# A change to a kernel

A Trainium2 kernel in Tile. Each change is traced through the code before it is run; then its result is given, and at the end why.

## The inputs

From the reference program:

~~~python
D_MODEL = 1024
BATCH = 1
SEQ = 2048
DEPTH = 2
GRID_W = 64
CHUNK = 128
Q_BLOCK = 128
D_A = D_MODEL // 2
H_A = 8
HD_A = D_A // H_A
D_B = D_MODEL // 2
HEAD_DIM = 64
H_B = D_B // HEAD_DIM
KV_HEADS = 2
Q_PER_KV = H_B // KV_HEADS
D_KV = KV_HEADS * HEAD_DIM
ROPE_AXIS_DIM = HEAD_DIM // 2
ROPE_THETA = 10000.0
EPS = 1e-6
SPLITS = (D_A, D_A, D_A, D_B, D_KV, D_KV, D_B)
D_IN = sum(SPLITS)
D_MIX = D_A + D_B
kernel_name = "hybrid_gmlp_axial_gqa_encoder"
_drawn_inputs = setup_inputs
def setup_inputs(seed: int = 0) -> dict:
    key = jax.random.key(seed)
    ks = jax.random.split(key, 12)
    f32 = jnp.float32
    x = jax.random.normal(ks[0], (BATCH, SEQ, D_MODEL), f32)
    w_in = jax.random.normal(ks[1], (DEPTH, D_MODEL, D_IN), f32) * D_MODEL ** -0.5
    w_out = jax.random.normal(ks[2], (DEPTH, D_MIX, D_MODEL), f32) * D_MIX ** -0.5
    pre_g = 1.0 + 0.05 * jax.random.normal(ks[3], (DEPTH, D_MODEL), f32)
    post_g = 1.0 + 0.05 * jax.random.normal(ks[4], (DEPTH, D_MODEL), f32)
    ln_a_g = 1.0 + 0.05 * jax.random.normal(ks[5], (DEPTH, D_A), f32)
    ln_a_b = 0.02 * jax.random.normal(ks[6], (DEPTH, D_A), f32)
    spatial_w = jax.random.normal(ks[7], (DEPTH, H_A, CHUNK, CHUNK), f32) * CHUNK ** -0.5
    spatial_b = 1.0 + 0.05 * jax.random.normal(ks[8], (DEPTH, H_A, CHUNK), f32)
    q_norm_g = 1.0 + 0.05 * jax.random.normal(ks[9], (DEPTH, HEAD_DIM), f32)
    k_norm_g = 1.0 + 0.05 * jax.random.normal(ks[10], (DEPTH, HEAD_DIM), f32)
    return {"x": x, "w_in": w_in, "w_out": w_out, "pre_g": pre_g, "post_g": post_g,
            "ln_a_g": ln_a_g, "ln_a_b": ln_a_b, "spatial_w": spatial_w, "spatial_b": spatial_b,
            "q_norm_g": q_norm_g, "k_norm_g": k_norm_g}
def setup_inputs(seed=0):
    import zlib
    import numpy as np
    out = dict(_drawn_inputs(seed))
    spreads = {}
    factors = {'ln_a_b': 3.579, 'q_norm_g': 8.0, 'k_norm_g': 8.0}
    for name, (base, spread) in spreads.items():
        noise = np.random.default_rng([zlib.crc32(name.encode()), seed]).standard_normal(out[name].shape)
        drawn = base * np.exp(spread * noise) if base else spread * noise
        out[name] = __import__('jax').numpy.asarray(drawn.astype(out[name].dtype))
    for name, factor in factors.items():
        out[name] = (out[name] * factor).astype(out[name].dtype)
    return out
~~~

## The kernel

This version passes the check below. Parts that the changes do not touch are left out, as marked.

~~~python
from contextlib import ExitStack
import concourse.bass as bass
import concourse.tile as tile
from concourse import bass_utils, mybir
from concourse.bass import ds, ts
from concourse.masks import make_identity
from concourse._compat import with_exitstack
F32 = mybir.dt.float32
F32R = mybir.dt.float32r
F16 = mybir.dt.float16
I32 = mybir.dt.int32
AF = mybir.ActivationFunctionType
# ... lines 13 to 16 left out
P = 128
D = 1024
ND = D // P
GRP = 512
TPG = GRP // P
NH = 8
HD = 64
NKV = 2
EPS = 1e-6
WB = 256
C_U, C_VA, C_GA, C_Q, C_K, C_GB = 0, 512, 1024, 1536, 2048, 2304
# ... lines 28 to 33 left out
def encoder(ctx: ExitStack, tc, x, w_in, w_out, pre_g, post_g, ln_a_g, ln_a_b,
            spatial_w, spatial_b, q_norm_g, k_norm_g, rope, out):
    nc = tc.nc
    S = x.shape[1]
    DEPTH = w_in.shape[0]
    NT = S // P
    NG = S // GRP
    HN = 2
    HALF = min(2, NG)
    const = ctx.enter_context(tc.tile_pool(name="const", bufs=1))
# ... lines 44 to 47 left out
    lay = ctx.enter_context(tc.tile_pool(name="lay", bufs=1))
    small = ctx.enter_context(tc.tile_pool(name="small", bufs=2))
    psum = ctx.enter_context(tc.tile_pool(name="psum", bufs=1, space=PSUM))
    dram = ctx.enter_context(tc.tile_pool(name="dram", bufs=1, space=DRAM))
    def big_t(shape, name, dt=F32R):
        return big.tile(shape, dt, name=name, tag="big")
    def w_t(shape, name, dt=F32R):
        return wp.tile(shape, dt, name=name, tag="w")
    def f_t(name, n=GRP, dt=F32):
        return fp.tile([P, n], dt, name=name, tag="f")
    def row_t(name, shape=(P, D), dt=F32):
        return rowp.tile(list(shape), dt, name=name, tag="row")
    def ps_t(name):
        return psum.tile([P, GRP], F32, name=name, tag="ps", bufs=7)
# ... lines 62 to 69 left out
    PE, ACT, DVE, POOL = Pinned(nc.tensor), Pinned(nc.scalar), Pinned(nc.vector), Pinned(nc.gpsimd)
    ident = const.tile([P, P], F32, name="ident")
    make_identity(nc, ident)
# ... lines 73 to 75 left out
    nc.vector.tensor_tensor(two, ident[:, 0:32], ident[:, 32:64], ALU.add)
    nc.vector.tensor_tensor(two, two, ident[:, 64:96], ALU.add)
    nc.vector.tensor_tensor(two, two, ident[:, 96:P], ALU.add)
# ... lines 79 to 81 left out
    ws_d = dram.tile([P, 2, NH * P], F32, name="ws_d")
    xn_d = [[dram.tile([P, D], F32, name=f"xn_{l}_{t}") for t in range(NT)] for l in range(DEPTH - 1)]
    q_d = [dram.tile([NH, 2, HD, GRP], F16, name=f"q_d{g}") for g in range(NG)]
    m_d = [dram.tile([NH, 2, GRP], F16, name=f"m_d{g}") for g in range(NG)]
    gb_d = [dram.tile([P, TPG, NH * HD], F32, name=f"gb_d{g}") for g in range(NG)]
    y_d = [dram.tile([P, ND, 2, GRP], F32, name=f"y_d{g}") for g in range(NG)]
# ... lines 88 to 94 left out
    def rsqrt_steps(ms, n, tag, v):
        y = small.tile([P, n], F32, name="rs_y", tag=f"rs_y{tag}")
        t = small.tile([P, n], F32, name="rs_t", tag=f"rs_t{tag}")
        steps = [lambda: v.tensor_scalar(y.bitcast(I32), ms.bitcast(I32), -0.5, RSQRT_MAGIC, ALU.mult, ALU.add)]
        for _ in range(3):
            steps += [lambda: v.tensor_tensor(t, y, y, ALU.mult),
                      lambda: v.scalar_tensor_tensor(t, t, -0.5, ms, ALU.mult, ALU.mult),
                      lambda: v.scalar_tensor_tensor(y, t, 1.5, y, ALU.add, ALU.mult)]
        return y, steps
    def rsqrt_row_steps(ss, z, tag, v):
        m = small.tile([P, 1], F32, name="rs_m", tag=f"rs_m{tag}")
        t = small.tile([P, 1], F32, name="rs_t", tag=f"rs_t{tag}")
        steps = [lambda: v.tensor_scalar(m, ss[:, 0:1], ss[:, 1:2], D * EPS, ALU.add, ALU.add),
                 lambda: v.tensor_scalar(z.bitcast(I32), m.bitcast(I32), -0.5, RSQRT_MAGIC, ALU.mult, ALU.add)]
        for c in (-3.0, -12.0, -768.0):
            steps += [lambda: v.tensor_scalar(t, z, z, m, ALU.mult, ALU.mult),
                      lambda c=c: v.tensor_scalar(z, t, c, z, ALU.add, ALU.mult)]
        return steps
    def rsqrt(ms, n, tag):
        y, steps = rsqrt_steps(ms, n, tag, nc.vector)
        for f in steps:
            f()
        return y
    class Obj:
        pass
    class Background:
# ... lines 121 to 123 left out
        def add(self, delay, f):
            self.jobs.append((self.now + delay, f))
            self.jobs.sort(key=lambda j: j[0])
        def tick(self):
            self.now += 1
            for _ in range(2):
                if self.jobs and self.jobs[0][0] <= self.now:
                    self.jobs.pop(0)[1]()
        def flush(self):
            while self.jobs:
                self.jobs.pop(0)[1]()
    sums = psum.tile([P, GRP], F32, name="sums")
    bg = Background()
    PASSES = ((0, 0), (0, 1), (1, 0))
    class Project:
# ... lines 139 to 146 left out
        def begin(self):
            self.w_kv = self.split_w(self.load_w([C_K]), 2)
        def gains(self):
            l = self.l
            self.two = lay.tile([P, 32], F32, name="two_v")
            self.gain_q = lay.tile([P, 2, HD], F32, name="gain_q")
            self.gain_k = lay.tile([P, 2, HD], F32, name="gain_k")
            for gain, src in ((self.gain_k, k_norm_g), (self.gain_q, q_norm_g)):
                nc.sync.dma_start(gain[:, 0, :], src[l].partition_broadcast(P))
                gv = gain[:, 1, :].rearrange("p (a h i) -> p a h i", a=2, h=2)
                sv = src[l].rearrange("(a h i) -> a h i", a=2, h=2)
                for h in range(2):
                    nc.sync.dma_start(gv[:, :, h, :], sv[:, 1 - h, :].partition_broadcast(P))
            top = small.tile([P, 2], F32, name="g_top")
            e = small.tile([P, 1], F32, name="g_exp")
            inv = small.tile([P, 1], F32, name="g_inv")
# ... lines 163 to 168 left out
            nc.vector.tensor_scalar(inv.bitcast(I32), ei, -1.0, float(254 << 23), ALU.mult, ALU.add)
            nc.vector.tensor_scalar(self.gain_k, self.gain_k, inv, None, ALU.mult)
            nc.vector.tensor_scalar(self.gain_q, self.gain_q, e, HD ** -0.5, ALU.mult, ALU.mult)
        def spatial_weights(self):
            l = self.l
            self.lng = lay.tile([P, 4], F32, name="lng")
            nc.sync.dma_start(self.lng, ln_a_g[l].rearrange("(t p) -> p t", p=P))
            self.zbias = lay.tile([P, 4, P], F32, name="zbias")
            wsT = row_t("wsT")
            for hf in range(2):
                raw = f_t("fa")
                nc.sync.dma_start(raw.rearrange("p (g j) -> p g j", g=4),
                                  spatial_w[l, 4 * hf:4 * hf + 4].rearrange("g i j -> i g j"))
                hi = f_t("fh", dt=F32R)
                lo = f_t("fl", dt=F32R)
                def t(hf=hf, raw=raw, hi=hi, lo=lo):
                    ps = ps_t("pt")
                    for g in range(4):
                        PE.transpose(ps[:, g * P:(g + 1) * P], raw[:, g * P:(g + 1) * P], ident)
                    sl = slice(hf * GRP, (hf + 1) * GRP)
                    nc.vector.tensor_copy(wsT[:, sl], ps)
                    nc.scalar.copy(hi, wsT[:, sl])
                    nc.gpsimd.tensor_tensor(lo, wsT[:, sl], hi.bitcast(F32), ALU.subtract)
                    nc.sync.dma_start(ws_d[:, 0, sl], hi.bitcast(F32))
                    nc.sync.dma_start(ws_d[:, 1, sl], lo.bitcast(F32))
                bg.add(WS_DELAY + 2 * hf, t)
            lnb = f_t("fb")
            nc.sync.dma_start(lnb, ln_a_b[l].partition_broadcast(P))
            sb = row_t("sb_row", (1, D))
            nc.sync.dma_start(sb, spatial_b[l:l + 1].rearrange("o g i -> o (g i)"))
            for c in range(4):
                def b(c=c):
                    ps = ps_t("pt")
                    PE.matmul(ps[:, 0:2 * P], lnb[:, c * P:(c + 1) * P], wsT[:, 2 * c * P:(2 * c + 2) * P],
                              start=True, stop=False)
                    PE.matmul(ps[:, 0:2 * P], ones1, sb[:, 2 * c * P:(2 * c + 2) * P], start=False, stop=True)
                    nc.vector.tensor_copy(self.zbias[0:HD, c, :], ps[0:HD, 0:P])
                    nc.vector.tensor_copy(self.zbias[HD:P, c, :], ps[HD:P, P:2 * P])
                bg.add(WS_DELAY + 8 + 2 * c, b)
        def load_w(self, cols):
            raw = w_t([P, ND, WB], "w_raw", F32)
            n = WB // len(cols)
            for i, c in enumerate(cols):
                nc.sync.dma_start(raw[:, :, i * n:(i + 1) * n],
                                  w_in[self.l, :, c:c + n].rearrange("(d p) e -> p d e", p=P))
            return raw
        def split_w(self, raw, n=4):
            hi = w_t([P, ND, WB], "w_hi")
            lo = w_t([P, ND, WB], "w_lo")
            for d in range(0, ND, n):
                sl = slice(d, d + n)
# ... lines 220 to 225 stand in the diff
            act, dve = (ACT, DVE) if tail else (nc.scalar, nc.vector)
            def prep(j):
                def f():
                    done = self.l > 0 and g < HN
                    src = h_d[g * TPG + j] if done else x_src(self.l, g * TPG + j)
                    if done:
                        xs[j] = xt = [f_t("x_h") for _ in range(2)]
                        for i in range(2):
                            nc.sync.dma_start(xt[i], src[:, i * GRP:(i + 1) * GRP])
                        return
                    row = row_t("x_t")
                    xs[j] = xt = [row[:, 0:GRP], row[:, GRP:D]]
                    nc.sync.dma_start(row, src)
                    if self.g_row is None:
                        self.norm_row()
                    junk = ps_t("sq")
                    parts = small.tile([P, 2], F32, name="ss_x", bufs=4)
                    for i in range(2):
                        nc.scalar.activation(junk, xt[i], AF.Square, accum_out=parts[:, i:i + 1])
                    z = small.tile([P, 1], F32, name="rs_x", bufs=4)
                    for f in rsqrt_row_steps(parts, z, "x", nc.vector):
                        f()
                    for i in range(2):
                        nc.vector.scalar_tensor_tensor(xt[i], xt[i], z, self.g_row[:, i * GRP:(i + 1) * GRP],
                                                       ALU.mult, ALU.mult)
                return f
            def trans(j, q):
                def f():
                    ps = ps_t("pt").rearrange("p (d t) -> p d t", d=4)
                    for d in range(4):
                        PE.transpose(ps[:, d, :], xs[j][q][:, d * P:(d + 1) * P], ident)
                    sl = slice(j * P, (j + 1) * P)
                    act.copy(hT[q][:, 0, :, sl], ps)
                    dve.tensor_tensor(hT[q][:, 1, :, sl], ps, hT[q].bitcast(F32)[:, 0, :, sl], ALU.subtract)
                return f
            return hT, [prep(j) for j in range(TPG)], [trans(j, q) for j in range(TPG) for q in range(2)]
        def proj_tok(self, hT, j, w, ps=None, c0=0):
            if ps is None:
                ps = ps_t("pp")
            n = 0
            for a, b in PASSES:
                for d in range(ND):
                    PE.matmul(ps[:, c0:c0 + WB], hT[d // 4][:, a, d % 4, j * P:(j + 1) * P], w[b][:, d, :],
                              start=(n == 0), stop=(n == 3 * ND - 1))
# ... lines 270 to 275 stand in the diff
            for a, b in PASSES:
                for d in range(ND):
                    PE.matmul(ps, w[b][:, d, c0:c0 + P], hT[d // 4][:, a, d % 4, :],
                              start=(n == 0), stop=(n == 3 * ND - 1))
                    n += 1
                    if n % 4 == 0:
                        bg.tick()
            return ps
        def rope_rows(self, g, gain):
            cs = f_t("fa").rearrange("p (t a d) -> p t a d", t=TPG, a=2)
            nc.sync.dma_start(cs.rearrange("p t a d -> p t (a d)"),
                              rope[g * GRP:(g + 1) * GRP, :].rearrange("(t p) e -> p t e", p=P))
# ... lines 288 to 311 stand in the diff
        def banked(self, hT, w):
            banks = []
            for i in range(TPG // 2):
                ps = self.proj_tok(hT, 2 * i, w)
                banks.append(self.proj_tok(hT, 2 * i + 1, w, ps, WB))
            return banks
        def do_kv(self, g, banks):
            k_st, k_lo, v32, _ = self.kv
            b4 = [ps.rearrange("p (t h d) -> p t h d", t=2, d=HD) for ps in banks]
            for i, ps in enumerate(b4):
                t = g * TPG + 2 * i
                nc.scalar.copy(v32[:, t:t + 2], ps[:, :, 2:4])
            krs = self.norm_rope([ps[:, :, 0:2] for ps in b4], NKV, self.rope_rows(g, self.gain_k))
            for i, kr in enumerate(krs):
                kk = f_t("kk").rearrange("p (n a d) -> p n a d", a=2, d=HD)
                for j in range(2):
                    nc.scalar.copy(kk[:, NKV * j:NKV * (j + 1)], kr[:, j].unsqueeze(2).broadcast_to([P, NKV, 2, HD]))
                    def trans(t=g * TPG + 2 * i + j, j=j, kk=kk):
                        pk = ps_t("pt")
                        for k in range(NKV):
                            PE.transpose(pk[:, k * P:(k + 1) * P], kk[:, NKV * j + k], ident)
                        pk = pk[:, 0:NKV * P].rearrange("p (k s) -> p k s", k=NKV)
                        tt = slice(t * P, (t + 1) * P)
# ... lines 335 to 349 stand in the diff
                    nc.vector.tensor_tensor(lo, ps, hi, ALU.subtract)
                    for a, part in enumerate((hi, lo)):
                        for h in range(2):
# ... lines 353 to 359 stand in the diff
            for j, v in enumerate(vs):
                st = small.tile([P, 6], F32, name="st_v")
                nc.vector.bn_stats(st, v)
                nc.vector.bn_aggr(mv[:, j], st)
            nc.vector.tensor_scalar_add(ms, mv[:, :, 1], EPS)
            rs = rsqrt(ms, TPG, "v")
            for j, vh in enumerate(vs):
                nc.vector.tensor_scalar(vh, vh, mv[:, j, 0:1], rs[:, j:j + 1], ALU.subtract, ALU.mult)
                s = Obj()
                def split(s=s, vh=vh):
                    s.hi = f_t("fh", dt=F32R)
                    s.lo = f_t("fl", dt=F32R)
                    nc.scalar.copy(s.hi, vh)
                    nc.gpsimd.tensor_tensor(s.lo, vh, s.hi.bitcast(F32), ALU.subtract)
                def mix(c, s=s, j=j):
                    if c == 0:
                        s.zt = f_t("fb").rearrange("p (c i) -> p c i", c=4)
                    pz = ps_t("pt")
                    cs, gs = slice(c * P, (c + 1) * P), slice(2 * c * P, (2 * c + 2) * P)
                    PE.matmul(pz[:, 0:WB], s.hi[:, cs], ws[0][:, gs], start=True, stop=False)
                    PE.matmul(pz[:, 0:WB], s.hi[:, cs], ws[1][:, gs], start=False, stop=False)
                    PE.matmul(pz[:, 0:WB], s.lo[:, cs], ws[0][:, gs], start=False, stop=True)
                    for h in range(2):
                        r = slice(h * HD, (h + 1) * HD)
                        nc.vector.scalar_tensor_tensor(s.zt[r, c, :], pz[r, h * P:(h + 1) * P],
                                                       self.lng[r, c:c + 1], self.zbias[r, c, :],
                                                       ALU.mult, ALU.add)
                    if c == 3:
                        nc.sync.dma_start(z_d[g][:, :, j * P:(j + 1) * P], s.zt)
                bg.add(1 + 5 * j, split)
                for c in range(4):
                    bg.add(VA_DELAY + 5 * j + c, lambda c=c, mix=mix: mix(c))
        def do_gate(self, g, c, pg, pu):
            z = f_t("fb")
            nc.sync.dma_start(z, z_d[g][:, c, :])
            th = f_t("fa")
            nc.scalar.activation(th, pg, AF.Tanh, scale=0.5)
            nc.vector.scalar_tensor_tensor(th, th, 1.0, pg, ALU.add, ALU.mult)
            nc.vector.tensor_tensor(th, pu, th, ALU.mult)
            nc.vector.scalar_tensor_tensor(th, th, 0.5, z, ALU.mult, ALU.mult)
            hi = f_t("fh", dt=F32R)
            lo = f_t("fl", dt=F32R)
            nc.scalar.copy(hi, th)
            nc.gpsimd.tensor_tensor(lo, th, hi.bitcast(F32), ALU.subtract)
            nc.sync.dma_start(y_d[g][:, c, 0], hi.bitcast(F32))
            nc.sync.dma_start(y_d[g][:, c, 1], lo.bitcast(F32))
        def do_gb(self, g, banks, b):
            for i, ps in enumerate(banks):
                th = f_t("fa")
                nc.scalar.activation(th, ps, AF.Tanh, scale=0.5)
                nc.vector.scalar_tensor_tensor(th, th, 1.0, ps, ALU.add, ALU.mult)
                nc.sync.dma_start(gb_d[g][:, 2 * i:2 * i + 2, b * WB:(b + 1) * WB],
                                  th.rearrange("p (t e) -> p t e", t=2))
        def scale_v(self):
            v32, v16 = self.kv[2:]
            top = small.tile([P, 2], F32, name="v_top")
            row = small.tile([1, 1], F32, name="v_row")
            e = small.tile([P, 1], F32, name="v_exp")
            nc.vector.tensor_reduce(top[:, 0:1], v32.rearrange("p t k d -> p (t k d)"), AX.X, ALU.max)
            nc.vector.tensor_reduce(top[:, 1:2], v32.rearrange("p t k d -> p (t k d)"), AX.X, ALU.min, negate=True)
            nc.vector.tensor_tensor(top[:, 0:1], top[:, 0:1], top[:, 1:2], ALU.max)
            def spread():
                ps = ps_t("pt")
                PE.transpose(ps[0:1, 0:P], top[:, 0:1], ident)
                nc.vector.tensor_reduce(row, ps[0:1, 0:P], AX.X, ALU.max)
            def spread_row():
                self.top = ps_t("pt")
                PE.matmul(self.top[:, 0:1], ones1, row, start=True, stop=True)
            def scale():
                nc.vector.tensor_copy(e, self.top[:, 0:1])
                ei = e.bitcast(I32)
                nc.vector.tensor_scalar(ei, ei, EXP_BITS, None, ALU.bitwise_and)
                nc.vector.tensor_scalar(ei, ei, float(64 << 23), None, ALU.max)
                nc.vector.tensor_scalar(ei, ei, -1.0, V_TOP, ALU.mult, ALU.add)
                nc.vector.tensor_scalar(self.two, two, e, None, ALU.mult)
            def apply(i):
                def f():
                    t = slice(4 * i, 4 * i + 4)
                    hi = v16[:, t, :, 0:HD]
                    nc.scalar.activation(hi, v32[:, t], AF.Copy, scale=e)
                    nc.vector.scalar_tensor_tensor(v16[:, t, :, HD:2 * HD], v32[:, t], e, hi, ALU.mult, ALU.subtract)
                return f
            bg.add(6, spread)
            bg.add(11, spread_row)
            bg.add(13, scale)
            for i in range(NT // 4):
                bg.add(14 + i, apply(i))
        def run(self, kv, first, last_jobs, first_wo):
            self.kv = kv
            hTs = {0: first}
            halves = [list(range(h, min(h + HALF, NG))) for h in range(0, NG, HALF)]
            w_kv = self.w_kv
            for n, gs in enumerate(halves):
                if len(gs) > 1:
                    hTs[gs[1]], preps, trans = self.hT_jobs(gs[1])
                    late = self.l == 0 and n == 0
                    for j, f in enumerate(preps):
                        if late:
                            bg.add(8 + j, f)
                        else:
                            f()
                    for m, f in enumerate(trans):
# ... lines 462 to 517 stand in the diff
                        if i == len(gs) - 1 and c == 3 and n + 1 < len(halves):
                            g2 = halves[n + 1][0]
                            hTs[g2], preps, trans = self.hT_jobs(g2)
                            for j in range(TPG):
                                preps[j]()
                            for m, f in enumerate(trans):
                                bg.add(6 + 2 * m, f)
                        pg = self.proj_ch(hTs[g], w, 0)
                        pu = self.proj_ch(hTs[g], w, P)
                        self.do_gate(g, c, pg, pu)
                        if i == 0 and c == 3 and n + 1 == len(halves):
                            hTs[g] = None
                            first_wo()
                        if i == 0 and raw is not None:
                            w_next = self.split_w(raw)
                    w = w_next
                w_kv = w
                bg.flush()
    KK_DELAY = 20
    Q_DELAY = 16
    PRE = 8
    SHARE_0 = 15
    SHARE = 15
    T_DELAY = 9
    VA_DELAY = 9
    LAG = 3
    LAG_LO = 3
    BATCH = 8
    N_HI = 12
    N_F = 4
    N_LO = 12
    LAST_0 = 5
    LAST_1 = 12
    WS_DELAY = 18
    def attend(l, kv, nxt):
        k_st, k_lo, _, v16 = kv
        wo = [[], []]
        g_post = None
        def wout_steps(cs, act, dve):
            for b in range(2):
                wo[b].append(big_t([P, ND // 2, D], "wo"))
            def step(c, hf):
                def f():
                    if hf == 0:
                        step.raw = row_t("wo_raw")
                        nc.sync.dma_start(step.raw, w_out[l, c * P:(c + 1) * P, :])
                    sl = slice(hf * GRP, (hf + 1) * GRP)
                    hi = wo[0][c // 4][:, c % 4, sl]
                    act.copy(hi, step.raw[:, sl])
                    dve.tensor_tensor(wo[1][c // 4][:, c % 4, sl], step.raw[:, sl], hi.bitcast(F32), ALU.subtract)
                return f
            return [step(c, hf) for c in cs for hf in range(2)]
        units = [(qb, h) for qb in range(NG) for h in range(NH)]
# ... lines 571 to 573 left out
        state = [Obj() for _ in units]
        pairs = [Obj() for _ in range(len(units) // 2)]
        def load_qm(u):
            qb, h = units[u]
            s = state[u]
            s.qm = f_t("q_m", dt=F16)
            nc.sync.dma_start(s.qm, q_d[qb][h].rearrange("a d t -> (a d) t"))
            s.mx = small.tile([P, TPG, NG], F32, name="mx", bufs=3)
        def load_q(u):
            qb, h = units[u]
            s = state[u]
            s.qs = f_t("q_st", dt=F16)
            nc.sync.dma_start(s.qs, q_d[qb][h].rearrange("a d t -> (a d) t"))
            s.q2 = f_t("q2", dt=F16)
            nc.sync.dma_start(s.q2[0:HD], q_d[qb][h, 0])
            nc.sync.dma_start(s.q2[HD:HD + 2], m_d[qb][h])
        def max_step(u, n, pe, dve):
            s = state[u]
            j, c = n // NG, n % NG
            kv = units[u][1] // (NH // NKV)
            ps = ps_t("pmax")
            pe.matmul(ps, s.qm[:, j * P:(j + 1) * P], k_st[:, kv, c * GRP:(c + 1) * GRP], start=True, stop=True)
            dve.tensor_reduce(s.mx[:, j, c:c + 1], ps, AX.X, ALU.max)
        def max_row(u, dve):
            s = state[u]
            s.m = small.tile([P, TPG], F32, name="m_neg", bufs=3)
            dve.tensor_reduce(s.m, s.mx, AX.X, ALU.max, negate=True)
        def stack_max(u, pe, act, dve):
            s = state[u]
            qb, h = units[u]
            ps = ps_t("t2")
            pe.transpose(ps[0:TPG, 0:P], s.m, ident)
            for i in range(2):
                rows = small.tile([TPG, P], F16, name="m_rows", bufs=4)
                if i == 0:
                    hi = rows
                    act.activation(rows, ps[0:TPG, 0:P], AF.Copy, bias=EXP_SHIFT)
                else:
                    dve.scalar_tensor_tensor(rows, ps[0:TPG, 0:P], EXP_SHIFT, hi, ALU.add, ALU.subtract)
                nc.sync.dma_start(m_d[qb][h, i].rearrange("(t p) -> t p", p=P), rows)
        def finish(u, k):
# ... lines 615 to 617 left out
            r, o = slice(side * HD, (side + 1) * HD), slice((1 - side) * HD, (2 - side) * HD)
            def half():
                if side == 0:
                    pr.o = f_t("o_pair")
                ACT.copy(pr.o[r], s.po[o])
            def whole():
                DVE.tensor_tensor(pr.o[r], s.po[r], pr.o[r], ALU.add)
            def den_t():
                s.ds = f_t("den")
                DVE.transpose(s.ds, sums)
            def den():
                s.pd = ps_t("pd")
                rows = s.ds.rearrange("p (t c j) -> p t c j", c=4, j=32)
                for c in range(4):
                    PE.matmul(s.pd[32 * c:32 * c + 32, 0:TPG], layers[l].two, rows[:, :, c, 0], start=True, stop=True)
            def rden():
                s.rd = small.tile([P, TPG], F32, name="rden")
                DVE.reciprocal(s.rd, s.pd[:, 0:TPG])
            def gate():
                gv = pr.gb[:, :, r]
                DVE.tensor_tensor(gv, gv, s.rd.unsqueeze(2).broadcast_to([P, TPG, HD]), ALU.mult)
            def gate_t():
                pr.pg = ps_t("pg")
                for j in range(TPG):
                    PE.transpose(pr.pg[:, j * P:(j + 1) * P], pr.gb[:, j, :], ident)
            def mul():
                DVE.tensor_tensor(pr.o, pr.pg, pr.o, ALU.mult)
            def split():
                y_hi = f_t("y_hi", dt=F32R)
                y_lo = f_t("y_lo", dt=F32R)
                ACT.copy(y_hi, pr.o)
                (DVE if u + 1 == len(units) else POOL).tensor_tensor(y_lo, pr.o, y_hi.bitcast(F32), ALU.subtract)
# ... lines 650 to 674 left out
        def part_steps():
            seq = []
            for j in range(TPG):
                s = Obj()
                def load(s=s, j=j):
                    s.y = w_t([P, ND, 2, P], "y_t")
                    nc.sync.dma_start(s.y.bitcast(F32)[:, 0:4], y_d[NG - 1][:, 0:4, :, j * P:(j + 1) * P])
                    s.o = row_t("o_t")
                def mm(n, c, a, b, hf, s=s):
                    def f():
                        if n == 0:
                            s.ps = ps_t("pout")
                        PE.matmul(s.ps, s.y[:, c, a, :], wo[b][0][:, c, hf * GRP:(hf + 1) * GRP],
                                  start=(n == 0), stop=(n == 11))
                    return f
                def evac(hf, s=s, j=j):
                    def f():
                        ACT.copy(s.o[:, hf * GRP:(hf + 1) * GRP], s.ps)
# ... lines 693 to 696 left out
                for hf in range(2):
                    mms = [(c, a, b) for c in range(4) for a, b in PASSES]
                    body += [mm(n, *m, hf) for n, m in enumerate(mms)] + [evac(hf)]
# ... lines 700 to 706 left out
        def product(s, lhs, c, b, hf, start, stop):
            PE.matmul(s.ps[hf], lhs, wo[b][c // 4][:, c % 4, hf * GRP:(hf + 1) * GRP], start=start, stop=stop)
        def out_steps(qb):
            loads, bodies = [], []
            for j in range(TPG):
# ... lines 712 to 714 left out
                def load(s=s, j=j):
                    s.y = w_t([P, ND, 2, P], "y_t")
                    for cs in (slice(0, 4), slice(4, ND)):
                        nc.sync.dma_start(s.y.bitcast(F32)[:, cs], y_d[qb][:, cs, :, j * P:(j + 1) * P])
                def begin(s=s, t=t):
                    s.x = row_t("x_r")
                    nc.sync.dma_start(s.x, x_src(l, t))
                    s.o = row_t("o_t")
                    s.ss = small.tile([P, 2], F32, name="ss_o", bufs=4)
                def mm(n, c, a, b, s, hf):
                    def f():
                        if n == 0:
                            s.ps[hf] = ps_t("pout")
                        product(s, s.y[:, c, a, :], c, b, hf, n == 0, n == 3 * ND - 1)
                    return f
                def evac(s, hf, t):
                    def f():
                        sl = slice(hf * GRP, (hf + 1) * GRP)
                        ACT.activation(s.o[:, sl], s.ps[hf], AF.Square, accum_out=s.ss[:, hf:hf + 1])
                        DVE.tensor_tensor(s.o[:, sl], s.ps[hf], g_post[:, sl], ALU.mult)
# ... lines 735 to 738 left out
                for hf in range(2):
                    mms = [(c, a, b) for c in range(ND) for a, b in PASSES]
                    body += [mm(n, *m, s, hf) for n, m in enumerate(mms)] + [evac(s, hf, t)]
# ... lines 742 to 744 left out
            for j, body in enumerate(bodies):
# ... lines 746 to 749 left out
        def last_steps():
            qb = NG - 1
            held = TPG // 2
            tiles = [Obj() for _ in range(TPG)]
            def load_y(i):
                def f():
                    y = w_t([P, ND, 2, P], "y_t").rearrange("p c a t -> p (c a t)")[:, 0:3 * 4 * P]
# ... lines 757 to 792 left out
            def add(s, hf):
                def f():
                    o = s.o[:, hf * GRP:(hf + 1) * GRP]
                    DVE.tensor_tensor(o, s.ps[hf], o, ALU.add)
                return f
# ... lines 798 to 830 left out
            def add(hf):
                def f():
                    sl = slice(hf * GRP, (hf + 1) * GRP)
                    DVE.scalar_tensor_tensor(s.o[:, sl], s.o[:, sl], z, s.x[:, sl], ALU.mult, ALU.add)
                    if last and nxt is None:
                        nc.sync.dma_start(x_dst(l, t)[:, sl], s.o[:, sl])
                return f
# ... lines 838 to 1033 left out
        for _ in att:
# ... lines 1035 to 1037 left out
def _rope_table(seq):
# ... lines 1039 to 1041 left out
    parts = []
# ... lines 1043 to 1048 left out
def kernel(**inputs):
# ... lines 1050 to 1057 left out
    shape = given[0][1].shape
# ... lines 1059 to 1067 left out
~~~

## The check

Each version is built for the chip and then run in the instruction-level simulator with its race detector on. The run must end, and the outputs must be finite and agree with the reference within bounds. A version can fail by a data race, a semaphore race, a deadlock, NaN or inf, wrong values, a read of memory that it has not written, or a refusal by the build. The simulator fills memory that was never written with NaN and refuses most reads of bytes that still belong to an earlier tile. Tile gives a tile its slot at its first write; tiles of one tag take their slots in the order in which the code first writes them, while other ready work may be reordered; a deadlock over slots is found when the kernel is built. The race detector takes semaphore waits and drains, with what follows from them, as order. Queue order serves between TensorE's matmuls and transposes, except in the row-tile case below; on another engine it does not order a compute instruction's write after an earlier compute instruction's read, whatever the distance. It also counts as data races, when nothing orders them, two engines on one PSUM bank and 32-partition quadrant, reads included; two matmuls from different row tiles of one tiling mode into one bank and quadrant; and two Pool instructions in which different Q7 cores both read or both write the same 16 partitions, the cores being counted from each operand's start partition. A wait on an engine's compute instruction covers its earlier compute instructions. Most reads of SBUF or PSUM bytes last written under another tensor's name are refused, padding included.

## Change 1, to the kernel above

~~~diff
--- before.py
+++ after.py
@@ -220,6 +220,19 @@
                 nc.scalar.copy(hi[:, sl], raw[:, sl])
                 nc.vector.tensor_tensor(lo[:, sl], raw[:, sl], hi.bitcast(F32)[:, sl], ALU.subtract)
             return hi, lo
+        def load_wide(self, c):
+            raws = [row_t("w_piece", (P, 2, 2 * WB)) for _ in range(ND // 2)]
+            for q, raw in enumerate(raws):
+                nc.sync.dma_start(raw, w_in[self.l, q * 2 * P:(q + 1) * 2 * P, c:c + 2 * WB]
+                                  .rearrange("(d p) e -> p d e", p=P))
+            return raws
+        def split_wide(self, raws):
+            parts = [[w_t([P, ND // 2, 2 * WB], name) for _ in range(2)] for name in ("w_hi", "w_lo")]
+            for q, raw in enumerate(raws):
+                hi, lo = [part[q // 2][:, q % 2 * 2:q % 2 * 2 + 2] for part in parts]
+                nc.scalar.copy(hi, raw)
+                nc.vector.tensor_tensor(lo, raw, hi.bitcast(F32), ALU.subtract)
+            return parts
         def hT_jobs(self, g, tail=False):
             hT = [big_t([P, 2, ND // 2, GRP], "hT") for _ in range(2)]
             xs = [None] * TPG
@@ -270,6 +283,17 @@
                     n += 1
                 bg.tick()
             return ps
+        def proj_wide(self, hT, j, w):
+            ps = ps_t("pp")
+            n = 0
+            for a, b in PASSES:
+                for d in range(ND):
+                    PE.matmul(ps, hT[d // 4][:, a, d % 4, j * P:(j + 1) * P], w[b][d // 4][:, d % 4, :],
+                              start=(n == 0), stop=(n == 3 * ND - 1))
+                    n += 1
+                    if n % 4 == 0:
+                        bg.tick()
+            return ps
         def proj_ch(self, hT, w, c0):
             ps = ps_t("pp")
             n = 0
@@ -288,24 +312,36 @@
             nc.gpsimd.tensor_tensor(cs, cs, gain.unsqueeze(1).broadcast_to([P, TPG, 2, HD]), ALU.mult)
             return cs
         def norm_rope(self, banks, n, tb):
-            ms = small.tile([P, len(banks), 2, n], F32, name="ms_q", tag=f"ms_q{n}")
+            T = banks[0].shape[1]
+            def heads(name):
+                return f_t(name).rearrange("p (t h d) -> p t h d", t=T, d=HD)[:, :, 0:n]
+            def quarters(t):
+                return t[:, 0].rearrange("p h (c s i) -> p h c s i", c=2, s=2)
+            ms = small.tile([P, len(banks), T, n], F32, name="ms_q", tag=f"ms_q{n}")
             for i, src in enumerate(banks):
-                sq = f_t("fb").rearrange("p (t h d) -> p t h d", t=2, d=HD)[:, :, 0:n]
+                sq = heads("fb")
                 nc.scalar.activation(sq, src, AF.Square)
                 nc.vector.tensor_reduce(ms[:, i], sq, AX.X, ALU.add)
             msf = ms.rearrange("p b t h -> p (b t h)")
             nc.vector.tensor_scalar(msf, msf, 1.0 / HD, EPS, ALU.mult, ALU.add)
-            rs = rsqrt(msf, len(banks) * 2 * n, f"q{n}").rearrange("p (b t h) -> p b t h", t=2, h=n)
+            rs = rsqrt(msf, len(banks) * T * n, f"q{n}").rearrange("p (b t h) -> p b t h", t=T, h=n)
             outs = []
             for i, src in enumerate(banks):
-                qn, t1, t2 = [f_t("fc").rearrange("p (t h d) -> p t h d", t=2, d=HD)[:, :, 0:n] for _ in range(3)]
-                nc.vector.tensor_tensor(qn, src, rs[:, i].unsqueeze(3).broadcast_to([P, 2, n, HD]), ALU.mult)
-                tbi = tb[:, 2 * i:2 * i + 2]
-                nc.gpsimd.tensor_tensor(t1, qn, tbi[:, :, 0:1, :].broadcast_to([P, 2, n, HD]), ALU.mult)
-                for c in range(0, HD, 32):
-                    for lo, hi in ((c, c + 16), (c + 16, c)):
-                        nc.vector.tensor_tensor(t2[:, :, :, lo:lo + 16], qn[:, :, :, hi:hi + 16],
-                                                tbi[:, :, 1:2, lo:lo + 16].broadcast_to([P, 2, n, 16]), ALU.mult)
+                qn, t1, t2 = [heads("fc") for _ in range(3)]
+                nc.vector.tensor_tensor(qn, src, rs[:, i].unsqueeze(3).broadcast_to([P, T, n, HD]), ALU.mult)
+                tbi = tb[:, T * i:T * i + T]
+                nc.gpsimd.tensor_tensor(t1, qn, tbi[:, :, 0:1, :].broadcast_to([P, T, n, HD]), ALU.mult)
+                if T == 1:
+                    q5, t5 = quarters(qn), quarters(t2)
+                    b5 = quarters(tbi[:, :, 1:2, :])
+                    for h in range(2):
+                        nc.vector.tensor_tensor(t5[:, :, :, h], q5[:, :, :, 1 - h],
+                                                b5[:, :, :, h].broadcast_to([P, n, 2, 16]), ALU.mult)
+                else:
+                    for c in range(0, HD, 32):
+                        for lo, hi in ((c, c + 16), (c + 16, c)):
+                            nc.vector.tensor_tensor(t2[:, :, :, lo:lo + 16], qn[:, :, :, hi:hi + 16],
+                                                    tbi[:, :, 1:2, lo:lo + 16].broadcast_to([P, T, n, 16]), ALU.mult)
                 nc.vector.tensor_tensor(qn, t1, t2, ALU.add)
                 outs.append(qn)
             return outs
@@ -335,15 +371,16 @@
                         nc.scalar.copy(k_st[:, :, tt], pk)
                         nc.vector.tensor_tensor(k_lo[0:HD, :, tt], pk[0:HD], k_st[0:HD, :, tt], ALU.subtract)
                     bg.add(KK_DELAY + 2 * (2 * i + j), trans)
-        def do_q(self, g, banks, b):
-            qrs = self.norm_rope([ps.rearrange("p (t h d) -> p t h d", t=2, d=HD) for ps in banks], 4,
-                                 self.rope_rows(g, self.gain_q))
-            for i, qr in enumerate(qrs):
-                def trans(i=i, qr=qr):
+        def do_q(self, g, banks, i, tb):
+            qrs = self.norm_rope([ps.rearrange("p (t h d) -> p t h d", t=1, d=HD) for ps in banks], NH,
+                                 tb[:, 2 * i:2 * i + 2])
+            for b in range(2):
+                def trans(b=b):
                     ps = ps_t("pt").rearrange("p (k t) -> p k t", k=2)
-                    for t in range(2):
+                    for t, qr in enumerate(qrs):
                         for k in range(2):
-                            PE.transpose(ps[:, k, t * P:(t + 1) * P], qr[:, t, 2 * k:2 * k + 2, :], ident)
+                            h = 4 * b + 2 * k
+                            PE.transpose(ps[:, k, t * P:(t + 1) * P], qr[:, 0, h:h + 2, :], ident)
                     hi = f_t("fh", dt=F16).rearrange("p (k t) -> p k t", k=2)
                     lo = f_t("fl", dt=F16).rearrange("p (k t) -> p k t", k=2)
                     nc.scalar.copy(hi, ps)
@@ -353,7 +390,7 @@
                             dst = q_d[g][4 * b + h:4 * b + 4:2, a, :, i * 2 * P:(i + 1) * 2 * P]
                             nc.sync.dma_start(dst.rearrange("k d t -> d k t"),
                                               part[h * HD:(h + 1) * HD])
-                bg.add(Q_DELAY + 2 * i, trans)
+                bg.add(Q_DELAY + 2 * b, trans)
         def do_va(self, g, vs, ws):
             mv = small.tile([P, TPG, 2], F32, name="mv_v")
             ms = small.tile([P, TPG], F32, name="ms_v")
@@ -462,56 +499,57 @@
                         bg.add((13 if late else T_DELAY) + 3 * m // 2, f)
                 if n == 0:
                     self.gains()
-                w = self.split_w(self.load_w([C_Q]))
+                w = self.split_wide(self.load_wide(C_Q))
                 for i, g in enumerate(gs):
                     if i == 0:
                         for f in self.stores:
                             f()
                         self.stores = []
-                    if i == len(gs) - 1:
-                        raw = self.load_w([C_Q + WB])
                     self.do_kv(g, self.banked(hTs[g], w_kv))
-                    if i == len(gs) - 1:
-                        w_next = self.split_w(raw)
-                        raw = self.load_w([C_VA])
-                    self.do_q(g, self.banked(hTs[g], w), 0)
+                raw = self.load_w([C_GB])
                 if n == 0:
                     self.spatial_weights()
+                for i, g in enumerate(gs):
+                    tb = self.rope_rows(g, self.gain_q)
+                    for j in range(0, TPG, 2):
+                        self.do_q(g, [self.proj_wide(hTs[g], j + k, w) for k in range(2)], j // 2, tb)
+                        if i == 0 and j == 0:
+                            w_next = self.split_w(raw)
                 w = w_next
+                raws = self.load_wide(C_VA)
+                if n + 1 == len(halves):
+                    self.scale_v()
                 for i, g in enumerate(gs):
-                    self.do_q(g, self.banked(hTs[g], w), 1)
+                    self.do_gb(g, self.banked(hTs[g], w), 0)
                     if i == 0:
-                        w_next = self.split_w(raw)
+                        w_next = self.split_wide(raws)
                 w = w_next
-                raw = self.load_w([C_VA + WB])
                 ws = [row_t("ws", dt=F32R) for _ in range(2)]
                 for i in range(2):
                     nc.sync.dma_start(ws[i].bitcast(F32), ws_d[:, i])
-                w = [w, self.split_w(raw)]
-                raw = self.load_w([C_GB])
-                for g in gs:
+                raw = self.load_w([C_GB + WB])
+                for i, g in enumerate(gs):
+                    if n + 1 == len(halves) and i == len(gs) - 1:
+                        last_jobs()
                     vs = []
                     for j in range(TPG):
-                        ps = self.proj_tok(hTs[g], j, w[0])
-                        self.proj_tok(hTs[g], j, w[1], ps, WB)
+                        ps = self.proj_wide(hTs[g], j, w)
                         v = f_t("fv")
                         nc.scalar.copy(v, ps)
                         vs.append(v)
                     self.do_va(g, vs, ws)
-                w = self.split_w(raw)
-                blocks = [[C_GB + WB]] + [[C_GA + c * P, C_U + c * P] for c in range(4)]
+                    if i == 0:
+                        w_next = self.split_w(raw)
+                w = w_next
+                blocks = [[C_GA + c * P, C_U + c * P] for c in range(4)]
                 if n + 1 < len(halves):
                     blocks.append([C_K])
-                if n + 1 == len(halves):
-                    self.scale_v()
-                    last_jobs()
-                for b in range(2):
-                    raw = self.load_w(blocks.pop(0))
-                    for i, g in enumerate(gs):
-                        self.do_gb(g, self.banked(hTs[g], w), b)
-                        if i == 0:
-                            w_next = self.split_w(raw)
-                    w = w_next
+                raw = self.load_w(blocks.pop(0))
+                for i, g in enumerate(gs):
+                    self.do_gb(g, self.banked(hTs[g], w), 1)
+                    if i == 0:
+                        w_next = self.split_w(raw)
+                w = w_next
                 for c in range(4):
                     raw = self.load_w(blocks.pop(0)) if blocks else None
                     for i, g in enumerate(gs):
~~~

### Trace

1. Hunks in order.
 - `load_wide`/`split_wide`: four `row`-tag pieces [P,2,512] (4 KiB) and four `w`-tag tiles [P,4,512] (8 KiB).
 - `proj_wide`: 24 matmuls of 512 columns into one `ps` bank, with a tick every 4.
 - `norm_rope`: T is taken from the bank shape, with a new T == 1 path through `quarters`.
 - `do_q`: one pair of token tiles with all 8 heads. The two `trans` jobs now run over head blocks b.
 - `run`: all `do_kv` calls come first, then `spatial_weights`, Q (wide), `do_gb` 0, VA (wide), `do_gb` 1. `scale_v` moves earlier, and `last_jobs` now stands ahead of the last group's VA.

2. `load_wide` shapes. Piece q takes rows 256q to 256q+255 as `(d p) e -> p d e`, giving [128,2,512], which matches the tile. C_Q+512 = 2048 and C_VA+512 = 1024 are the section ends. In `split_wide`, `q % 2 * 2` gives 0,2,0,2 and `q // 2` gives 0,0,1,1, so d = 2q and 2q+1 land at `[d // 4][:, d % 4]`. That is what `proj_wide` reads. Each 8 KiB `w` tile equals the old [P,8,256] tile. The copy goes to F32R on ScalarE and the subtraction runs on VectorE, both in SBUF, as in `split_w`.

3. `proj_wide`. The output is 512 fp32 = 2 KiB, one bank. `start` is set only at n = 0 and `stop` at n = 23. The bank holds one group, so no other group's bits are cleared.

4. `norm_rope` with T = 1, n = 8. `heads` gives [P,1,8,64]. `quarters(qn)` is [P,8,2,2,16]. `b5[:, :, :, h]` is [P,1,2,16], broadcast to [P,8,2,16]. For h = 0, offsets c..c+15 take qn at c+16 times the table at c; h = 1 is the reverse. This equals the old four-way loop. For K, T = 2 and the old path remains. `ms` has 2·1·8 = 16 columns, the same number as the old 2·2·4.

5. `do_q` layout. For block b and k, heads 4b+2k and 4b+2k+1 fill partitions 0-63 and 64-127. `dst` takes heads `4*b+h:4*b+4:2`, so h = 0 gives 4b and 4b+2, matching k = 0 and 1. The tokens are `i*2P` onward, and `qrs` holds tiles 2i and 2i+1. These values are right.

6. Weight order in `run`. `raw` = C_GB feeds the first `do_gb` and C_GB+WB the second. `blocks` then yields GA/U 0 before the c loop, three more inside it, and C_K at c = 3 when another half follows. The order holds. `scale_v` needs all of v32, and every `do_kv` has now been emitted. What `last_jobs` does is left out.

7. The delayed jobs depend on tick counts, and `do_kv` of the second group has moved, so the ticks need counting. In `proj_tok`, `bg.tick()` is indented under `for a, b in PASSES`, outside the d loop: 3 ticks per token tile, hence 12 per `banked`. Old order with gs = [0,1]: `do_kv(0)` ticks 1-12, `do_q(0)` ticks 13-24, and `do_kv(1)` starts with the count at 24.

8. Who writes hT of group 1 in layer 0, first half? `late` is true, so the preps are added at 8+j and the transposes at `13 + 3*m//2`. For m = 0..7 the due ticks are 13, 14, 16, 17, 19, 20, 22, 23. The last, 23, lies just before 24, so the old order was covered.

9. New order: `do_kv(0, banked(hTs[0], w_kv))` uses ticks 1-12, and the next trip calls `banked(hTs[1], w_kv)` at count 12. Are any of group 1's transposes emitted by then? `tick` pops only jobs with `self.jobs[0][0] <= self.now`, and m = 0 is due at 13. In `proj_tok(hTs[1], 0, w_kv)`, pass (0,0) emits eight matmuls reading `hT[d // 4][:, 0, d % 4, 0:P]` before its own first tick. At that point neither `big` tile of group 1 has been written.

10. Could another line write it? Only `trans` writes `hT[q]`, through `act.copy` and `dve.tensor_tensor`, and both sit in the bg jobs. Nothing printed between the `bg.add` calls and the second `do_kv` flushes the queue. `self.stores` runs at i == 0; its contents are left out, but for layer 0 no printed line makes it advance the count. Tile orders accesses by the order in which the code traces them, so a later write becomes a write after the read and is not a producer for it.

11. The remaining trips of that call: j = 1 starts at count 15 and needs jobs due at 16 and 17; j = 2 at 18 needs 19 and 20; j = 3 at 21 needs 22 and 23. Each tile is read ahead of its transposes. A backlog could only delay the jobs further.

12. Non-late halves use T_DELAY 9: due at 9, 10, 12, 13, 15, 16, 18, 19 against starts at 12, 15, 18, 21. These are covered, so the fault is confined to the first half of layer 0.

13. Other places, briefly. The row and w pool sizes are left out. `w_piece` readers need nothing from later rows, and a late `w_next` waits only on matmuls that do not need it, so no slot cycle is visible. For `z_d`, the last mix is due 27 ticks after `do_va(1)`, while the first gate comes after 24+12 = 36 ticks. That holds unless the unseen `last_jobs` creates a long queue.

14. Weighing: arithmetic, layouts and weight order hold. The certain fault on every schedule is the K/V projection of group 1 in layer 0, which reads hT before any instruction has written it. The forecast is a refused or NaN-filled read of unwritten SBUF, met early in the run; a builder complaint about the same read is the lesser alternative.

Verdict before the run: it reads memory that it has not written, or goes out of bounds (chance of passing: 4 in 100).

### Result

The version read memory that it had not written, or went out of bounds.

~~~text
RuntimeError: Attempt to read data for sbuf tensor hT_255 (id: 38) accessed memory that's uninitialized
~~~

## Trying a fix

Step 9 found it: `hT_255`, read uninitialized, is likely the layer-0 group-1 `hT`, whose first transpose is due at 13 while `do_kv` reads it from count 12. The late delays must meet reads starting at 12, 15, 18 and 21; changing them preserves the new K/V order.

~~~diff
--- before.py
+++ after.py
@@ -493,9 +493,9 @@
                     for j, f in enumerate(preps):
                         if late:
-                            bg.add(8 + j, f)
+                            bg.add(4 + j, f)
                         else:
                             f()
                     for m, f in enumerate(trans):
-                        bg.add((13 if late else T_DELAY) + 3 * m // 2, f)
+                        bg.add(T_DELAY + 3 * m // 2, f)
                 if n == 0:
                     self.gains()
~~~

Preps now fall at 4 to 7 and transposes at 9, 10, 12, 13, 15, 16, 18 and 19, so both halves of each token tile are traced before its projection. The row order stays pieces first, then `x_t`. The moved delays could still bring a slot deadlock, the pool sizes being left out, and `last_jobs` or jobs already queued could still expose a later early read, since the first fault stopped the run early. A pass is more likely than not. Chance of passing: 66 in 100.

The patched version passed the check.

The pass confirms that the two shortened delays cure the early read; no chip ran the patched version. It adds no barrier or flush and keeps the wide tiles and the new K/V order. By the counts, the shorter delay of the transposes is the part that mends the read: preps due at 8 to 11 would still have come before transposes due from 9 on. It gives up four ticks of the late start of the preps and four of the transposes'. Each token tile's last transpose is due two ticks before its projection starts. The printed code shows no other place to mend.

## Why change 1 failed

The rule comes from the code: a background job's instructions exist only once a tick or a flush pops them, and Tile adds no wait on a write traced later. Before the change, `do_q` of group 0 stood between the two `do_kv` calls and supplied the ticks that the `late` delays relied on. The message does not name the reader; the first K/V matmul is the likely one. A chip would take whatever bytes lie there and give wrong K and V for tokens 512 to 1023 (not run).

The trace in hindsight. Steps 7 to 9 decided it. Recounted, their numbers hold, as do the starts at 15, 18 and 21 in step 11, the due times in step 12, and the 27 against 36 ticks in step 13. Step 13 left slot cycles open because the pool sizes are left out, and its `z_d` margin leaned on the unseen `last_jobs`. The failing run reached a simulator read, so its build found no slot deadlock. The patched version keeps the wide tiles, `scale_v`, `last_jobs` and the gate order, and passed, which settles both doubts for the check.

To carry over. When a change reorders, adds or removes projections, or alters their ticks or a job's delay, in a kernel whose producers are queued by tick count, recount the ticks before each consumer against the latest due tick of the jobs that write its operand, separately for every delay variant such as `late`, and allow for a backlog, since a tick pops at most two jobs.
